# Time-shared SBUF region for the softmax phase, with low-part staging, deferred weight splits and the key/value group change reworked around it

A Trainium2 kernel in Tile, reviewed for correctness before it was run.

## The reference

~~~python
import jax, jax.numpy as jnp
from jax import lax
import numpy as np
D_MODEL = 1024
BATCH = 1
SEQ = 1024
DEPTH = 2
GRID_W = 64
CTX_LEN = 256
N_MIXERS = 2
N_Q_HEADS = 16
N_KV_HEADS = 4
HEAD_DIM = 128
ATTN_WIDTH = N_Q_HEADS * HEAD_DIM
KV_WIDTH = N_KV_HEADS * HEAD_DIM
ATTN_PROJ = 2 * ATTN_WIDTH + 2 * KV_WIDTH
WINDOW = 128
BLOCK = 128
ROPE_BASE = 10000.0
CONV_WIDTH = 2 * D_MODEL
CONV_PROJ = 3 * CONV_WIDTH
CONV_K = 31
EPS = 1e-6
kernel_name = "hybrid_swa_sink_conformer_prefix_dit"
def rmsnorm(x, g):
    xf = x.astype(jnp.float32)
    y = xf * lax.rsqrt(jnp.mean(xf * xf, axis=-1, keepdims=True) + EPS)
    return (y * g.astype(jnp.float32)).astype(x.dtype)
def layernorm(x, g, b):
    xf = x.astype(jnp.float32)
    mu = jnp.mean(xf, axis=-1, keepdims=True)
    xc = xf - mu
    y = xc * lax.rsqrt(jnp.mean(xc * xc, axis=-1, keepdims=True) + EPS)
    return (y * g.astype(jnp.float32) + b.astype(jnp.float32)).astype(x.dtype)
def modulate(h, shift, scale):
    return h * (1 + scale) + shift
def axial_rope_tables(s):
    rows = s // GRID_W
    row = jnp.repeat(jnp.arange(rows), GRID_W).astype(jnp.float32)
    col = jnp.tile(jnp.arange(GRID_W), rows).astype(jnp.float32)
    n_axis = HEAD_DIM // 4
    inv = ROPE_BASE ** (-jnp.arange(n_axis, dtype=jnp.float32) / n_axis)
    ang = jnp.concatenate([row[:, None] * inv, col[:, None] * inv], axis=-1)
    return jnp.cos(ang), jnp.sin(ang)
def apply_rope(x, cos, sin):
    half = HEAD_DIM // 2
    xf = x.astype(jnp.float32)
    x1, x2 = xf[..., :half], xf[..., half:]
    cs, sn = cos[None, :, None, :], sin[None, :, None, :]
    return jnp.concatenate([x1 * cs - x2 * sn, x2 * cs + x1 * sn], axis=-1).astype(x.dtype)
def split_heads(t, n):
    return t.reshape(t.shape[0], t.shape[1], n, HEAD_DIM)
def sink_softmax(sink_l, *parts):
    first = parts[0]
    sink_col = jnp.broadcast_to(sink_l.astype(jnp.float32)[None, :, :, None, None], first.shape[:-1] + (1,))
    p = jax.nn.softmax(jnp.concatenate([sink_col, *parts], axis=-1), axis=-1)
    out, off = [], 1
    for part in parts:
        out.append(p[..., off:off + part.shape[-1]])
        off += part.shape[-1]
    return out
def context_attention(qc, kc, vc, sink):
    b, n = qc.shape[:2]
    g = N_Q_HEADS // N_KV_HEADS
    qg = qc.reshape(b, n, N_KV_HEADS, g, HEAD_DIM)
    sc = jnp.einsum('bqhgd,bkhd->bhgqk', qg, kc, preferred_element_type=jnp.float32) * (HEAD_DIM ** -0.5)
    (p,) = sink_softmax(sink.reshape(N_KV_HEADS, g), sc)
    o = jnp.einsum('bhgqk,bkhd->bqhgd', p.astype(vc.dtype), vc)
    return o.reshape(b, n, ATTN_WIDTH)
def windowed_attention(q, k, v, kc, vc, sink):
    b, s = q.shape[:2]
    nb = s // BLOCK
    g = N_Q_HEADS // N_KV_HEADS
    scale = HEAD_DIM ** -0.5
    span = BLOCK + 2 * WINDOW
    qb = jnp.moveaxis(q.reshape(b, nb, BLOCK, N_KV_HEADS, g, HEAD_DIM), 1, 0)
    pad = ((0, 0), (WINDOW, WINDOW), (0, 0), (0, 0))
    kp = jnp.pad(k, pad)
    vp = jnp.pad(v, pad)
    qi = jnp.arange(BLOCK)[:, None]
    kj = jnp.arange(span)[None, :]
    band = jnp.abs((kj - WINDOW) - qi) <= WINDOW
    sink_l = sink.reshape(N_KV_HEADS, g)
    def block_fn(args):
        qblk, blk = args
        start = blk * BLOCK
        kw = lax.dynamic_slice_in_dim(kp, start, span, axis=1)
        vw = lax.dynamic_slice_in_dim(vp, start, span, axis=1)
        key_pos = start - WINDOW + jnp.arange(span)
        mask = band & ((key_pos >= 0) & (key_pos < s))[None, :]
        s_win = jnp.einsum('bqhgd,bkhd->bhgqk', qblk, kw, preferred_element_type=jnp.float32) * scale
        s_win = jnp.where(mask, s_win, -jnp.inf)
        s_ctx = jnp.einsum('bqhgd,bchd->bhgqc', qblk, kc, preferred_element_type=jnp.float32) * scale
        p_ctx, p_win = sink_softmax(sink_l, s_ctx, s_win)
        o = (jnp.einsum('bhgqc,bchd->bqhgd', p_ctx.astype(vc.dtype), vc)
             + jnp.einsum('bhgqk,bkhd->bqhgd', p_win.astype(vw.dtype), vw))
        return o
    out = lax.map(block_fn, (qb, jnp.arange(nb)))
    return jnp.moveaxis(out, 0, 1).reshape(b, s, ATTN_WIDTH)
def attention_layer(h_lat, h_ctx, w_in, sink, w_out, cos, sin, ctx_out):
    q_end, k_end, v_end = ATTN_WIDTH, ATTN_WIDTH + KV_WIDTH, ATTN_WIDTH + 2 * KV_WIDTH
    proj = h_lat @ w_in
    q = apply_rope(split_heads(proj[..., :q_end], N_Q_HEADS), cos, sin)
    k = apply_rope(split_heads(proj[..., q_end:k_end], N_KV_HEADS), cos, sin)
    v = split_heads(proj[..., k_end:v_end], N_KV_HEADS)
    z = proj[..., v_end:]
    if ctx_out:
        proj_c = h_ctx @ w_in
        kc = split_heads(proj_c[..., q_end:k_end], N_KV_HEADS)
        vc = split_heads(proj_c[..., k_end:v_end], N_KV_HEADS)
        oc = context_attention(split_heads(proj_c[..., :q_end], N_Q_HEADS), kc, vc, sink)
        y_ctx = (oc * jax.nn.silu(proj_c[..., v_end:])) @ w_out
    else:
        kv_c = h_ctx @ w_in[:, q_end:v_end]
        kc = split_heads(kv_c[..., :KV_WIDTH], N_KV_HEADS)
        vc = split_heads(kv_c[..., KV_WIDTH:], N_KV_HEADS)
        y_ctx = None
    o = windowed_attention(q, k, v, kc, vc, sink)
    y = (o * jax.nn.silu(z)) @ w_out
    return y, y_ctx
def conformer_conv_branch(h, w_in, b_in, dw_w, dw_b, ln_g, ln_b, w_out):
    proj = h @ w_in + b_in
    a, gl, z = jnp.split(proj, 3, axis=-1)
    u = a * jax.nn.sigmoid(gl)
    u = lax.conv_general_dilated(u, dw_w[:, None, :], window_strides=(1,),
                                 padding=[(CONV_K // 2, CONV_K // 2)],
                                 dimension_numbers=('NWC', 'WIO', 'NWC'),
                                 feature_group_count=CONV_WIDTH) + dw_b
    u = jax.nn.silu(layernorm(u, ln_g, ln_b))
    return (u * jax.nn.silu(z)) @ w_out
def setup_inputs(seed: int = 0) -> dict:
    key = jax.random.key(seed)
    ks = jax.random.split(key, 20)
    n_attn = (DEPTH + N_MIXERS - 1) // N_MIXERS
    n_conv = DEPTH // N_MIXERS
    nrm = jax.random.normal
    f32 = jnp.float32
    return {
        "x": nrm(ks[0], (BATCH, SEQ, D_MODEL), f32),
        "c": nrm(ks[1], (BATCH, D_MODEL), f32),
        "ctx": nrm(ks[2], (BATCH, CTX_LEN, D_MODEL), f32),
        "c_ctx": nrm(ks[3], (D_MODEL,), f32),
        "ada_w": nrm(ks[4], (DEPTH, D_MODEL, 3 * D_MODEL), f32) * D_MODEL ** -0.5,
        "ada_b": nrm(ks[5], (DEPTH, 3 * D_MODEL), f32) * 0.01,
        "norm_g": 1.0 + 0.01 * nrm(ks[6], (DEPTH, D_MODEL), f32),
        "attn_w_in": nrm(ks[7], (n_attn, D_MODEL, ATTN_PROJ), f32) * D_MODEL ** -0.5,
        "attn_sink": nrm(ks[8], (n_attn, N_Q_HEADS), f32) * 0.5,
        "attn_w_out": nrm(ks[9], (n_attn, ATTN_WIDTH, D_MODEL), f32) * ATTN_WIDTH ** -0.5,
        "conv_w_in": nrm(ks[10], (n_conv, D_MODEL, CONV_PROJ), f32) * D_MODEL ** -0.5,
        "conv_b_in": nrm(ks[11], (n_conv, CONV_PROJ), f32) * 0.01,
        "conv_dw_w": nrm(ks[12], (n_conv, CONV_K, CONV_WIDTH), f32) * CONV_K ** -0.5,
        "conv_dw_b": nrm(ks[13], (n_conv, CONV_WIDTH), f32) * 0.01,
        "conv_ln_g": 1.0 + 0.01 * nrm(ks[14], (n_conv, CONV_WIDTH), f32),
        "conv_ln_b": nrm(ks[15], (n_conv, CONV_WIDTH), f32) * 0.01,
        "conv_w_out": nrm(ks[16], (n_conv, CONV_WIDTH, D_MODEL), f32) * CONV_WIDTH ** -0.5,
        "final_g": 1.0 + 0.01 * nrm(ks[17], (D_MODEL,), f32),
    }
def reference(x, c, ctx, c_ctx, ada_w, ada_b, norm_g, attn_w_in, attn_sink, attn_w_out,
              conv_w_in, conv_b_in, conv_dw_w, conv_dw_b, conv_ln_g, conv_ln_b, conv_w_out, final_g):
    s = x.shape[1]
    cos, sin = axial_rope_tables(s)
    silu_c = jax.nn.silu(c)
    silu_cc = jax.nn.silu(c_ctx)
    h_ctx_stream = ctx
    for i in range(DEPTH):
        kind = i % N_MIXERS
        j = i // N_MIXERS
        ctx_out = any(l % N_MIXERS == 0 for l in range(i + 1, DEPTH))
        need_ctx_in = (kind == 0) or ctx_out
        shift, scale, gate = jnp.split((silu_c @ ada_w[i] + ada_b[i])[:, None, :], 3, axis=-1)
        h_lat = modulate(rmsnorm(x, norm_g[i]), shift, scale)
        h_ctx = None
        if need_ctx_in:
            shift_c, scale_c, gate_c = jnp.split(silu_cc @ ada_w[i] + ada_b[i], 3, axis=-1)
            h_ctx = modulate(rmsnorm(h_ctx_stream, norm_g[i]), shift_c, scale_c)
        if kind == 0:
            y, y_ctx = attention_layer(h_lat, h_ctx, attn_w_in[j], attn_sink[j], attn_w_out[j],
                                       cos, sin, ctx_out)
        else:
            conv_args = (conv_w_in[j], conv_b_in[j], conv_dw_w[j], conv_dw_b[j],
                         conv_ln_g[j], conv_ln_b[j], conv_w_out[j])
            y = conformer_conv_branch(h_lat, *conv_args)
            y_ctx = conformer_conv_branch(h_ctx, *conv_args) if ctx_out else None
        x = x + gate * y
        if ctx_out:
            h_ctx_stream = h_ctx_stream + gate_c * y_ctx
    return rmsnorm(x, final_g)
_drawn_inputs = setup_inputs
def setup_inputs(seed=0):
    import zlib
    import numpy as np
    out = dict(_drawn_inputs(seed))
    spreads = {}
    factors = {'ada_b': 5.506,
     'norm_g': 8.0,
     'attn_sink': 8.0,
     'conv_b_in': 54.106,
     'conv_dw_b': 64.0,
     'conv_ln_g': 64.0,
     'conv_ln_b': 64.0,
     'final_g': 31.974}
    for name, (base, spread) in spreads.items():
        noise = np.random.default_rng([zlib.crc32(name.encode()), seed]).standard_normal(out[name].shape)
        drawn = base * np.exp(spread * noise) if base else spread * noise
        out[name] = __import__('jax').numpy.asarray(drawn.astype(out[name].dtype))
    for name, factor in factors.items():
        out[name] = (out[name] * factor).astype(out[name].dtype)
    return out
~~~

## The kernel before

This version passed the check below.

Parts that the change does not touch are left out, as marked.

~~~python
from contextlib import ExitStack
from collections import deque
import numpy as np
import concourse.bass as bass
import concourse.tile as tile
from concourse import mybir
from concourse._compat import with_exitstack
F32 = mybir.dt.float32
F32R = mybir.dt.float32r
AF = mybir.ActivationFunctionType
ALU = mybir.AluOpType
P = 128
D = 1024
T = 1024
CT = 256
KT = D // P
NH = 16
NG = 4
HD = 128
AW = NH * HD
KW = NG * HD
CW = 2 * D
NJ = CW // P
TAPS = 31
EPS = 1e-6
SCALE = HD ** -0.5
NEG = -1.0e30
TB = T // P
ADA_FP = ((0, 0), (0, 1), (0, 2), (0, 3), (1, 0), (1, 1), (2, 0), (2, 1))
ADA_G = ()
FILL = (12, 15, 11, 12)
DEFER = 6
EARLY = 2
FIRST = 5
EARLY_ROWS = 7
EARLY_FROM = 1
KEEP = 8
BYBLOCK = 3
ZV = (1, 4, 7)
P_COST = 1.5
D_COST = 0.75
JSPLIT = 15
ZFROM = 8
EA = 2
LOWS = 5
LATE_FROM = 7
LN_AT = (1, 6, 7)
LN1_AT = ((0, 2), (1, 0), (1, 1))
class Pages:
    def __init__(self, pool, n, tag, words):
        self.pool, self.tag, self.words = pool, tag, words
        self.free_ = deque(range(n))
        self.at = {}
        self.count = 0
    def alloc(self, dt, shape=None, name="pg"):
        if not self.free_:
            raise RuntimeError(str([t[1].name for t in self.at.values()]))
        i = self.free_.popleft()
        self.count += 1
        t = self.pool.tile([P] + list(shape or [self.words]), dt, tag=f"{self.tag}{i}",
                           name=f"{name}_{self.tag}_{self.count}", bufs=1)
        self.at[id(t)] = (i, t)
        return t
    def free(self, *ts):
        for t in ts:
            i, _ = self.at.pop(id(t))
            self.free_.append(i)
class InOrder:
    def __init__(self, tc, eng):
        self.tc, self.eng, self.on = tc, eng, False
    def __getattr__(self, name):
        f = getattr(self.eng, name)
        def call(*a, **k):
            r = f(*a, **k)
            return self.tc.keep_in_program_order(r) if self.on else r
        return call
@with_exitstack
def backbone_kernel(
    ctx_stack: ExitStack,
    tc: tile.TileContext,
    x, c, ctx, c_ctx, ada_w, ada_b, norm_g, attn_w_in, attn_sink, attn_w_out,
    conv_w_in, conv_b_in, conv_dw_w, conv_dw_b, conv_ln_g, conv_ln_b, conv_w_out, final_g,
    k_cos, k_sin, k_mask, k_ident, k_sel,
    out,
):
    nc = tc.nc
    V, A, G, PE, SY = (InOrder(tc, e) for e in (nc.vector, nc.scalar, nc.gpsimd, nc.tensor, nc.sync))
    def pin(which):
        for k, e in zip("VAGPS", (V, A, G, PE, SY)):
            e.on = k in which
    PSUM = bass.MemoryType.PSUM
    cpool = ctx_stack.enter_context(tc.tile_pool(name="cpool", bufs=1))
    pgpool = ctx_stack.enter_context(tc.tile_pool(name="pages", bufs=1))
    ps = ctx_stack.enter_context(tc.tile_pool(name="ps", bufs=2, space=PSUM))
    dr = ctx_stack.enter_context(tc.tile_pool(name="dr", bufs=1, space=bass.MemoryType.DRAM))
    pg = Pages(pgpool, 45, "page", 1024)
    hp = Pages(pgpool, 6, "half", 528)
    uid = [0]
    def nm(s):
        uid[0] += 1
        return f"{s}_{uid[0]}"
    def ps_s():
        return ps.tile([P, 1024], F32, tag="s", name=nm("pss"), bufs=2)
    oflip = [0]
    def ps_o(i=None):
        if i is None:
            oflip[0] ^= 1
            i = oflip[0]
        return ps.tile([P, 512], F32, tag=f"o{i}", name=nm("pso"), bufs=1)
    def ps_g():
        return ps.tile([P, 512], F32, tag="g", name=nm("psg"), bufs=2)
    flip = [0]
# ... lines 113 to 115 left out
    def ctile(shape, dt, name):
        return cpool.tile(shape, dt, tag=name, name=name, bufs=1)
    def small(shape, dt=F32, name="sm", bufs=2):
        return cpool.tile(shape, dt, tag=f"{name}", name=nm(name), bufs=bufs)
# ... lines 120 to 123 left out
    def stt(out, in0, scalar, in1, op0, op1):
        return V.scalar_tensor_tensor(out=out, in0=in0, scalar=scalar, in1=in1, op0=op0, op1=op1)
    def split_lo(eng, lo, full, hi):
        return tt(eng, lo, full, hi.bitcast(F32), ALU.subtract)
    ident = ctile([P, P], F32, "ident")
    vt = ctile([P, P], F32, "vt")
# ... lines 130 to 143 left out
    G.memset(ones, 1.0)
    def rstd_of(ssum, n, width, between=lambda: None):
        ms = small([P, width], name=f"ms{width}")
        V.tensor_scalar(out=ms, in0=ssum, scalar1=1.0 / n, scalar2=EPS, op0=ALU.mult, op1=ALU.add)
        sq = small([P, width], name=f"sq{width}")
        act(sq, ms, AF.Sqrt)
        between()
        r = small([P, width], name=f"rr{width}")
        V.reciprocal(r, sq)
        q = small([P, width], name=f"rq{width}")
        tt(V, q, r, r, ALU.mult)
        tt(V, q, q, ms, ALU.mult)
        V.tensor_scalar(out=q, in0=q, scalar1=-0.5, scalar2=1.5, op0=ALU.mult, op1=ALU.add)
        r2 = small([P, width], name=f"r2{width}")
        tt(V, r2, r, q, ALU.mult)
        return r2
    def mm3(o, wh, wl, rh, rl, start, stop):
        PE.matmul(o, wh, rh, start=start, stop=False)
        PE.matmul(o, wh, rl, start=False, stop=False)
        PE.matmul(o, wl, rh, start=False, stop=stop)
    behind = []
    class WStream:
        def __init__(self, srcs, nraw=2, lo_eng=None, hp=False):
            self.hp = hp
            self.srcs = srcs
            self.raw, self.hl = {}, {}
            self.nl = self.ns = 0
            self.nraw = nraw
            self.lo_eng = lo_eng or (lambda i: V)
        def load(self):
            if self.nl >= len(self.srcs) or self.nl - self.ns >= self.nraw:
                return
            i = self.nl
            r = pg.alloc(F32, [KT, P], "wraw")
            SY.dma_start(out=r, in_=self.srcs[i].rearrange("(k p) n -> p k n", p=P))
            self.raw[i] = r
            self.nl += 1
        def split(self, low=None):
            if self.ns >= self.nl:
                return
            i = self.ns
            r = self.raw.pop(i)
            h, l = pg.alloc(F32R, [KT, P], "whi"), pg.alloc(F32R, [KT, P], "wlo")
            if self.hp:
                with tc.high_priority():
                    act(h, r, AF.Copy)
                    split_lo(self.lo_eng(i), l, r, h)
            else:
                ins = act(h, r, AF.Copy)
                if behind:
                    after(ins, anchor_exp)
                    after(split_lo(self.lo_eng(i), l, r, h), anchor_rec)
                elif low is not None:
                    low.append(lambda: (split_lo(self.lo_eng(i), l, r, h), pg.free(r)))
                else:
                    split_lo(self.lo_eng(i), l, r, h)
            if low is None or behind:
                pg.free(r)
            self.hl[i] = (h, l)
            self.ns += 1
        def need(self, i):
            while self.ns <= i:
                self.load()
                self.split()
            return self.hl[i]
        def done(self, i):
            pg.free(*self.hl.pop(i))
    W = attn_w_in[0]
    def wcol(c0):
        return W[:, c0:c0 + P]
    wk = [wcol(AW + g * P) for g in range(NG)]
    wv = [wcol(AW + KW + g * P) for g in range(NG)]
    chunks = []
    cidx = {}
    def add_chunk(key, src):
        cidx[key] = len(chunks)
        chunks.append(src)
    for key, src in (("k", 0), wk[0]), (("q", 0), wcol(0)), (("v", 0), wv[0]):
        add_chunk(key, src)
    for h in range(NH):
        zq = [(("z", h), wcol(AW + 2 * KW + h * P))]
        if h + 1 < NH:
            zq.insert(1 if h < 4 or h % 4 == 3 else 0, (("q", h + 1), wcol((h + 1) * P)))
        for key, src in zq:
            add_chunk(key, src)
        if h % 4 == 3 and h + 1 < NH:
            add_chunk(("k", h // 4 + 1), wk[h // 4 + 1])
            add_chunk(("v", h // 4 + 1), wv[h // 4 + 1])
    wsA = WStream(chunks, nraw=4, lo_eng=lambda i: V if i else G)
    NPR = KT // 2
    R = {}
    araw = {}
    def ada_load(pr, pages=range(4)):
        if pr not in R:
            R[pr] = hp.alloc(F32, None, "arow")
            araw[pr] = [pg.alloc(F32, [2, 2, 256], "araw") for _ in range(4)]
        for i in pages:
            for j in range(2):
                SY.dma_start(out=araw[pr][i][:, :, j],
                             in_=ada_w[0, i * 256:i * 256 + 256, j * D + pr * 256:j * D + pr * 256 + 256]
                             .rearrange("(k p) n -> p k n", p=P))
        for j in range(2 if 3 in pages else 0):
            SY.dma_start(out=R[pr][4:5, j * 256:j * 256 + 256], in_=ada_b[0:1, j * D + pr * 256:j * D + pr * 256 + 256])
    def load_rows(src, n):
        ts = [pg.alloc(F32, [1024], "x") for _ in range(n)]
        for i in range(n):
            SY.dma_start(out=ts[i], in_=src[i * P:(i + 1) * P, :])
        return ts
    zer_pg = hp.alloc(F32, None, "zer")
# ... lines 253 to 271 left out
    def idle(n):
        o = gb
        for _ in range(n):
            PE.matmul(o, zr[:, 0:P], zr, start=True, stop=True)
    cs = ctile([P, 16], F32, "cs")
    pin("PVAG")
# ... lines 278 to 284 left out
    idle(18)
    root = small([P, 1], name="root", bufs=1)
    act(root, cs[:, 0:1], AF.Square)
    act(root, root, AF.Sqrt)
# ... lines 289 to 292 left out
    def sumsq(tok, acc):
        junk = pg.alloc(F32, [1024], "junk")
        act(junk, tok, AF.Square, accum_out=acc)
        pg.free(junk)
    squares = {}
    def square(ts, which):
        n = len(ts)
        if id(ts) not in squares:
            squares[id(ts)] = small([P, n], name=f"ssx{n}", bufs=2)
        for i in which:
            sumsq(ts[i], squares[id(ts)][:, i:i + 1])
    def normalise(ts, engs, between=lambda: None):
        r = rstd_of(squares.pop(id(ts)), D, len(ts), between)
        for i in range(len(ts)):
            if engs[i] is A:
                act(ts[i], ts[i], AF.Copy, scale=r[:, i:i + 1])
            else:
                engs[i].tensor_scalar(out=ts[i], in0=ts[i], scalar1=r[:, i:i + 1], scalar2=1.0, op0=ALU.mult, op1=ALU.mult)
# ... lines 311 to 315 left out
    V.tensor_copy(cf[:, :, 0:2], csv)
    def modulated(psrc, dsts, s, b, n, lo_eng):
        f = pg.alloc(F32, [1024], "hf")
        V.tensor_scalar(out=f[:, 0:n], in0=psrc, scalar1=s, scalar2=b, op0=ALU.mult, op1=ALU.add)
# ... lines 320 to 322 left out
        pg.free(f)
    def ada_split(pr, pages=range(4)):
        for i in pages:
            if (pr, i) not in ADA_FP:
# ... lines 327 to 334 left out
    ada_o, ada_n = {}, {}
    def ada_mm(pr, pages=range(4)):
        if pr not in ada_o:
            ada_o[pr], ada_n[pr] = ps_o(0), 0
# ... lines 339 to 408 left out
    def x_mm(kt, half, acc, which):
        sl = slice(half * 512, half * 512 + 512)
        for n in which:
            w = wsA.hl[n]
            mm3(acc[n], w[0][:, kt], w[1][:, kt], Hh[kt][:, sl], Hl[kt][:, sl], kt == 0, kt == KT - 1)
    def rope_start(o, sl, pool=hp, q=A):
        qe, qs, m = (pool.alloc(F32, None, "rope") for _ in range(3))
        e, w, r = qe[:, 0:512], qs[:, 0:512], m[:, 0:512]
# ... lines 417 to 421 left out
    def rope_end(started, sl, dh, dl, eng, rest=G):
# ... lines 423 to 427 left out
        pool.free(*pgs)
    def rope(o, sl, dh, dl, eng):
        rope_end(rope_start(o, sl), sl, dh, dl, eng)
    acc0 = [sa[:, 0:512], sa[:, 512:1024], ga]
# ... lines 432 to 520 left out
    hp.free(zr_pg)
    lo, hi = slice(0, 512), slice(512, 1024)
    rk0, rq0 = rope_start(acc0[0], lo, hp, SY), rope_start(acc0[1], lo, pg, SY)
    x_mm(6, 1, acc1, range(3))
    x_mm(7, 1, acc1, range(3))
    pin("P")
    def vt_split(vf, n, dh, dl):
# ... lines 528 to 530 left out
        t3 = tp[:, 0:n].rearrange("p (a b) -> p a b", b=P)
        act(dh, t3, AF.Copy)
        split_lo(V, dl, t3, dh)
    mask_pg = pg.alloc(F32, [1024], "mask")
    mask = mask_pg[:, 0:768]
# ... lines 536 to 538 left out
    ozd = dr.tile([NH, P, T], F32, tag="ozd", name="ozd")
# ... lines 540 to 562 left out
    gd = [dr.tile([1, D], F32, tag=f"gd{i}", name=f"gd{i}") for i in range(2)]
    mod1 = ctile([P, 16], F32, "mod1")
    acc_a = mask_pg[:, 768:1024]
    ada_raw = [cpool.tile([P, n], F32, tag=t, name=t + "_raw", bufs=1)[:, 0:256]
               for t, n in (("dww", NJ * TAPS), ("wsum", NJ * 16))]
    anchor = []
    anchor_scale = []
    anchor_exp, anchor_rec = [], []
    def after(ins, anchor=anchor):
        if anchor:
            tc.add_manual_dep(ins.ins, anchor[0].ins.name, mybir.DependencyInfo(
                mybir.DependencyClass.NoSync, mybir.DependencyReason.DATA), reason="behind the softmax")
    def ada_rest():
        todo = [(l, c0) for l, c0 in [(0, 2048 + 256 * i) for i in range(4)] + [(1, 256 * i) for i in range(12)]]
# ... lines 577 to 580 left out
        load(0)
        for i, (l, c0, kt) in enumerate(todo):
            if i + 1 < len(todo):
                load(i + 1)
            raw = ada_raw[i % 2]
            if kt == 0:
                ins = V.tensor_scalar(out=acc_a, in0=raw, scalar1=cs[:, kt:kt + 1], scalar2=None, op0=ALU.mult)
            else:
                ins = stt(acc_a, raw, cs[:, kt:kt + 1], acc_a, ALU.mult, ALU.add)
            after(ins)
            after(ins, anchor_rec)
            yield
            if kt < KT - 1:
# ... lines 594 to 600 left out
            if c0 >= 2048:
                PE.matmul(o[0:1, 0:256], ones[:, 0:1], acc_a, start=True, stop=True)
                V.tensor_copy(acc_a[0:1], o[0:1, 0:256])
                SY.dma_start(out=gd[l][:, c0 - 2048:c0 - 1792], in_=acc_a[0:1])
            else:
                for b in range(2):
                    PE.matmul(o[:, b:b + 1], acc_a[:, b * P:b * P + P], ones[:, 0:1], start=True, stop=True)
                V.tensor_copy(mod1[:, c0 // P:c0 // P + 2], o[:, 0:2])
    adag = ada_rest()
    Wo = attn_w_out[0]
    Wp = conv_w_out[0]
    NK = NJ // 2
    wolA, wolC = (dr.tile([2, NK, P, 2, 512], F32, tag=n, name=n) for n in ("wolA", "wolC"))
    def pair_rows(ap, m, kk):
        return ap[kk * 256:kk * 256 + 256, m * 512:m * 512 + 512].rearrange("(a p) n -> p a n", p=P)
    def low_parts():
        items = [(pair_rows(w, m, kk), d[m, kk]) for w, d in ((Wo, wolA), (Wp, wolC)) for m in range(2) for kk in range(NK)]
        for src, dst in items:
            raw = pg.alloc(F32, [2, 512], "low")
            SY.dma_start(out=raw, in_=src)
            yield "open"
            for b in range(2):
                hi = hp.alloc(F32R, None, "lhi")
                after(act(hi[:, 0:512], raw[:, b], AF.Copy), anchor_exp)
                after(split_lo(G, raw[:, b], raw[:, b], hi[:, 0:512]), anchor_scale)
                hp.free(hi)
                if b == 0:
                    yield "open"
            SY.dma_start(out=dst, in_=raw)
            pg.free(raw)
            yield "shut"
    subs = [(h, m) for h in range(2) for m in range(2)]
    seqB = [(s, kk) for s in range(len(subs)) for kk in range(NK)]
    later = deque()
    def proj_attn():
        st, oz = {}, {}
        todo = {"load": 0, "split": 0}
        def load(i):
            s, kk = seqB[i]
            h, m = subs[s]
            w, wl = pg.alloc(F32, [2, 512], "wo"), pg.alloc(F32R, [2, 512], "wol")
            SY.dma_start(out=w, in_=pair_rows(Wo, m, kk))
            SY.dma_start(out=wl.bitcast(F32), in_=wolA[m, kk])
            st[i] = [w, wl]
            if m == 0:
                f = pg.alloc(F32, [2, 512], "ozf")
                SY.dma_start(out=f, in_=ozd[2 * kk:2 * kk + 2, :, h * 512:h * 512 + 512].rearrange("a p n -> p a n"))
                oz[(h, kk)] = f
        def split(i):
            s, kk = seqB[i]
            h, m = subs[s]
            w, wl = st[i]
            wh = pg.alloc(F32R, [2, 512], "woh")
            act(wh, w, AF.Copy)
            pg.free(w)
            st[i] = (wh, wl)
            if m == 0:
                f = oz[(h, kk)]
                oh, ol = pg.alloc(F32R, [2, 512], "ozh"), pg.alloc(F32R, [2, 512], "ozl")
                act(oh, f, AF.Copy)
                split_lo(V, ol, f, oh)
                pg.free(f)
                oz[(h, kk)] = (oh, ol)
        def ahead(i, nl, ns):
            while todo["load"] <= min(i + nl, len(seqB) - 1):
                load(todo["load"])
                todo["load"] += 1
            while todo["split"] <= min(i + ns, len(seqB) - 1):
                split(todo["split"])
                todo["split"] += 1
        def block(s, kk, b, acc, w, o):
            for e in range(2):
                lh, ll = (t[:, e, b * P:b * P + P] for t in o)
                for a, c in ((lh, w[0]), (lh, w[1]), (ll, w[0])):
                    PE.matmul(acc, a, c[:, e], start=kk == 0 and e == 0 and a is lh and c is w[0],
                              stop=kk == NK - 1 and e == 1 and a is ll)
                    yield
        for i in range(EA):
            ahead(i, 0, -1)
            yield
        ahead(0, 1, 0)
        yield
        banks = {4: ps_g(), 5: ps_g()}
        for i in range(EARLY_ROWS):
            ahead(i, EA, min(1, EARLY_ROWS - 1 - i))
            for b in range(2):
                yield from block(0, i, b, banks[4 + b], st[i], oz[(0, i)])
        yield "early"
        ta, tb = ps_s(), ps_s()
        for i in range(4):
            banks[i] = (ta, tb)[i // 2][:, i % 2 * 512:i % 2 * 512 + 512]
        held = []
        xr = None
        for i, (s, kk) in enumerate(seqB):
            h, m = subs[s]
            acc = [banks[b] for b in ((4, 5, 0, 1), (2, 3, 4, 5), (0, 1, 4, 5), (2, 0, 3, 1))[s]]
            ahead(i, EA, 0)
            if kk == 4:
                xr = [pg.alloc(F32, [2, 512], "xr") for _ in range(2)]
                for b in range(4):
                    SY.dma_start(out=xr[b // 2][:, b % 2],
                                 in_=x[0, (4 * h + b) * P:(4 * h + b + 1) * P, m * 512:m * 512 + 512])
            w, o = st.pop(i), oz[(h, kk)]
            if i >= len(seqB) - BYBLOCK:
                ahead(i, EA, 1)
                held.append((kk, w, o))
                bgA(s, kk)
                if kk == NK - 1:
                    for b in range(4):
                        for k2, w, o in held:
                            run(block(s, k2, b, acc[b], w, o))
                        evac0(s, b, acc[b], xr)
                    for k2, w, o in held:
                        pg.free(*w, *o)
                continue
            for b in range(2 if i < EARLY_ROWS else 0, 4):
                run(block(s, kk, b, acc[b], w, o))
                if b == 2:
                    ahead(i, EA, 1)
            pg.free(*w)
            if m:
                pg.free(*oz.pop((h, kk)))
            bgA(s, kk)
            if kk == NK - 1:
                for b in range(4):
                    evac0(s, b, acc[b], xr)
    x1 = {}
    def evac0(s, b, acc, xr):
# ... lines 729 to 733 left out
        if m == 0:
            x1[b] = small([P, 2], name="ssf", bufs=8)
        t, ss = x1[(m, b // 2)][:, b % 2], x1[b]
        tt(V, t, acc, gbc0[0][:, ns], ALU.mult)
# ... lines 738 to 740 left out
        SY.dma_start(out=x1d[rows, ns], in_=t)
        junk = hp.alloc(F32, None, "junk")
        act(junk[:, 0:512], t, AF.Square, accum_out=ss[:, m:m + 1])
        hp.free(junk)
        if m == 0:
            return
# ... lines 747 to 755 left out
        if b == 3:
            h2pg[h] = []
            for kt in range(KT):
                later.append(lambda h=h, kt=kt: turn_in(h, kt))
    def turn_in(h, kt):
        if kt % 2 == 0:
# ... lines 762 to 774 left out
    x1d = dr.tile([T, D], F32, tag="x1d", name="x1d")
# ... lines 776 to 798 left out
    def finish(kind, n, half, o, d):
        sl = slice(half * 512, half * 512 + 512)
        if kind in "kv" and half == 2:
            c = kvt[n][2]
            if kind == "k":
                act(c[:, 0], o[:, 0:CT], AF.Copy)
                split_lo(V, c[:, 1], o[:, 0:CT], c[:, 0])
                return None
        if kind in "qk":
            return rope(o, sl, d[0][:, sl], d[1][:, sl], G if kind == "q" and n else V)
        if kind == "z":
            act(d[:, sl], o, AF.Tanh, scale=0.5)
# ... lines 811 to 813 left out
        f = hp.alloc(F32, None, "vf")
        act(f[:, 0:w], o[:, 0:w], AF.Copy)
        def tail():
            if half == 2:
# ... lines 818 to 834 left out
    def gemm_ctx(wc, o):
        for kt in range(KT):
            h, l = (t[:, kt % 4] for t in Hc[kt // 4])
            for a, b in ((0, h), (0, l), (1, h)):
                PE.matmul(o[:, 0:CT], wc[a][:, kt], b, start=kt == 0 and a == 0 and b is h, stop=kt == KT - 1 and a == 1)
                yield
    PARTS = {"q": (0, 1), "z": (0, 1), "k": (0, 1, 2), "v": (2, 0, 1)}
    def job(key):
        kind, n = key
        i = cidx[key]
# ... lines 845 to 848 left out
        for half in PARTS[kind]:
            o = ps_g()
            gh = gemm_ctx(wc, o) if half == 2 else gemm_half(wc, half, o)
            for m, _ in enumerate(gh):
                yield
                if m == DEFER - 1 and late:
# ... lines 855 to 863 left out
        if key == ("v", NG - 1):
            for t in Hc:
                pg.free(*t)
    def run(gen):
        for _ in gen:
            pass
    fillq = deque()
    finished = set()
    def fill(n, until=None):
        while n > 0 and fillq and until not in finished:
            try:
                next(fillq[0][1])
                n -= 1
            except StopIteration:
                finished.add(fillq.popleft()[0])
    ready = set()
    def enqueue(key):
        fillq.append((key, job(key)))
    ptile = {}
    def scores(h, qb):
        g = h // 4
        q = qt[h]
        kk = kvt[g]
        c = kk[2]
        k0, k1 = max(qb - 1, 0), min(qb + 1, TB - 1)
        nw = (k1 - k0 + 1) * P
        s = ps_s()
        w0 = 512 - nw
        qsl = slice(qb * P, qb * P + P)
        ksl = slice(k0 * P, k0 * P + nw)
        for n, (a, b) in enumerate(((0, 0), (0, 1), (1, 0))):
            PE.matmul(s[:, w0:512], q[a][:, qsl], kk[b][:, ksl], start=n == 0, stop=n == 2)
            PE.matmul(s[:, 512:768], q[a][:, qsl], c[:, b], start=n == 0, stop=n == 2)
        p = pg.alloc(F32, [1024], "p")
        sc8 = small([P, 3], name="sc", bufs=6)
        nmx, l0, ri = (sc8[:, i:i + 1] for i in range(3))
        w = nw + CT
        G.tensor_copy(p[:, w:w + 1], nsink[:, h:h + 1])
        sc = dict(scale=-SCALE, scalar=nsink[:, h:h + 1], op0=ALU.add, op1=ALU.min, accum_out=nmx)
        if qb == TB - 1:
            ttr = V.tensor_tensor_reduce(
                out=p[:, 0:w].rearrange("p (a b) -> p a b", a=2),
                in0=s[:, w0:768].rearrange("p (a b) -> p a b", a=2),
                in1=mask.rearrange("p (a b) -> p a b", a=2)[:, :, 0:256],
                **sc)
        else:
            ttr = V.tensor_tensor_reduce(out=p[:, 0:w], in0=s[:, w0:768], in1=mask[:, 640 - w:640], **sc)
        anchor_exp[:] = [act(p[:, 0:w + 1], p[:, 0:w + 1], AF.Exp, bias=nmx, scale=-1.0, accum_out=l0)]
        anchor_rec[:] = [V.reciprocal(ri, l0)]
        anchor_scale[:] = [G.tensor_scalar(out=p[:, 0:w], in0=p[:, 0:w], scalar1=ri, scalar2=1.0, op0=ALU.mult, op1=ALU.mult)]
        ptile[(h, qb)] = p
    def transposes(h, qb):
        p = ptile.pop((h, qb))
        k0, k1 = max(qb - 1, 0), min(qb + 1, TB - 1)
        nb = k1 - k0 + 1
        tb = ps_s()
        ql = qb % 4
        rels = []
        for kb in range(k1, k0 - 1, -1):
            rel = 1 - (kb - qb)
            rels.append(rel)
            PE.transpose(tb[:, rel * P:(rel + 1) * P], p[:, (kb - k0) * P:(kb - k0 + 1) * P], ident)
        for i in range(2):
            PE.transpose(tb[:, (3 + i) * P:(4 + i) * P], p[:, (nb + i) * P:(nb + i + 1) * P], ident)
        pg.free(p)
        tv = tb[:, 0:640].rearrange("p (a b) -> p a b", b=P)
        for r0, r1 in (((0, 2), (3, 5)) if qb == 0 else ((1, 5),) if qb == TB - 1 else ((0, 5),)):
            b0 = 1 + ql + 4 * r0
            bs = slice(b0, b0 + 4 * (r1 - r0 - 1) + 1, 4)
            act(pthi[:, bs], tv[:, r0:r1], AF.Copy)
            anchor[:] = [split_lo(V, ptlo[:, bs], tv[:, r0:r1], pthi[:, bs])]
    def pv(h, half):
        g = h // 4
        while ("z", h, half) not in ready:
            fill(1)
        c, vh, vl = kvt[g][2:5]
        o = ps_o()
        q0 = half * 4
        work = [(*(c[:, n, i * P:i * P + P] for n in (2, 3)), slice(13 + 4 * i, 17 + 4 * i), slice(0, 512)) for i in range(2)]
        for kb in range(max(q0 - 1, 0), min(q0 + 4, TB - 1) + 1):
            qa, qz = max(kb - 1, q0), min(kb + 1, q0 + 3)
            b0 = 1 + 4 * (1 - (kb - qa)) + (qa - q0)
            n = qz - qa + 1
            if n == 1 and kb > qa:
                work.append((vh[:, kb], vl[:, kb], slice(0, 5, 4), slice(256, 512)))
            elif n == 1:
                work.append((vh[:, kb], vl[:, kb], slice(9, 22, 12), slice(0, 256)))
            else:
                work.append((vh[:, kb], vl[:, kb], slice(b0, b0 + 5 * (n - 1) + 1, 5),
                             slice((qa - q0) * P, (qz - q0 + 1) * P)))
        for n, (a, b, ps_, os_) in enumerate(work):
            last = n == len(work) - 1
            PE.matmul(o[:, os_], a, pthi[:, ps_], start=n == 0, stop=False)
            PE.matmul(o[:, os_], a, ptlo[:, ps_], start=False, stop=False)
            PE.matmul(o[:, os_], b, pthi[:, ps_], start=False, stop=last)
        sl = slice(half * 512, half * 512 + 512)
        oz = hp.alloc(F32, None, "oz")
# ... lines 961 to 963 left out
        if half:
            pg.free(zt.pop(h))
            pg.free(*qt.pop(h))
    d0 = [target(kind, 0) for kind in "kqv"]
    tails = [finish("v", 0, 0, acc0[2], d0[2])]
# ... lines 969 to 971 left out
    o = ps_o(0)
    run(gemm_ctx(wsA.hl[0], o))
    rope_end(rk0, lo, *(t[:, lo] for t in d0[0]), V, V)
    tails.append(finish("v", 0, 1, acc1[2], d0[2]))
    rope_end(rq0, lo, *(t[:, lo] for t in d0[1]), V, V)
    rq1 = rope_start(acc1[1], hi, pg, SY)
    finish("k", 0, 2, o, d0[0])
    rk1 = rope_start(acc1[0], hi, hp, SY)
    o = ps_o(1)
    run(gemm_ctx(wsA.hl[2], o))
    tails.append(finish("v", 0, 2, o, d0[2]))
    rope_end(rq1, hi, *(t[:, hi] for t in d0[1]), V, V)
    rope_end(rk1, hi, *(t[:, hi] for t in d0[0]), V, V)
    for i in range(3):
        wsA.done(i)
    wsA.nraw = 2
    wsA.load()
    load_vecs()
    fill(6)
    tails[0]()
    fill(3)
    scores(0, 0)
    tails[1]()
    fill(3)
    tails[2]()
    fill(3)
    scores(0, 1)
    fill(4)
    steps = [(h, qb) for h in range(NH) for qb in range(TB)]
    lows = low_parts()
    lstate = ["shut"]
    pvq = deque()
    for _ in range(2):
        next(adag)
    for i, (h, qb) in enumerate(steps):
        if i == 3:
            turn_vecs()
            behind.append(1)
        if qb == 0:
            for n in (() if h % 4 == 3 else (h + 1,) if h % 4 or not h else (h, h + 1)):
                for key in ((("z", n), ("q", n + 1)) if n < 4 or n % 4 == 3 else (("q", n + 1), ("z", n))):
                    if key[1] < NH:
                        enqueue(key)
        if (h, qb) == (NH - 1, EARLY_FROM):
            run(lows)
            for _ in range(EA + 1):
                next(projA)
            fillq.append((("wo", 0), early_proj()))
        if lstate[0] == "open" or h and (h % 4 < 3 or qb < LOWS):
            lstate[0] = next(lows, "shut")
        nxt = steps[i + 1] if i + 1 < len(steps) else None
        regroup = nxt and nxt[1] == 0 and nxt[0] % 4 == 0
        ahead = steps[i + 2] if i + 2 < len(steps) else None
        if ahead and ahead[1] == 0:
            fill(1000, ("q", h + 1))
        if ahead and ahead[0] // 4 == h // 4:
            scores(*ahead)
        if not regroup:
            fill(FILL[0 if h < 4 else 1 if h % 4 == 0 else 2 if h < 12 else 3])
        if pvq:
            pv(*pvq.popleft())
        if regroup:
            g = nxt[0] // 4
            old = kvt[g - 1]
            run(job(("k", g)))
            transposes(h, qb)
            run(job(("v", g)))
            pv(h, 1)
            pg.free(*old)
            scores(*nxt)
            vlate.pop(g)()
            scores(*ahead)
            continue
        transposes(h, qb)
        if qb % 4 == 3:
            pvq.append((h, qb // 4))
        for _ in range(2 if qb == 1 or qb == 6 and h % 2 else 1):
            next(adag, None)
    while pvq:
        fill(12)
        pv(*pvq.popleft())
    behind.clear()
    fill(1000)
    pg.free(*kvt[NG - 1])
    pg.free(mask_pg)
    def gate_rows(i):
        t = pg.alloc(F32, [1024], "gate")
        SY.dma_start(out=t, in_=gd[i].partition_broadcast(P).rearrange("p o d -> p (o d)"))
        return t
    for _ in adag:
        pass
    stt(mod1[:, 8:16], mod1[:, 8:16], 1.0, vt[:, 104:112], ALU.add, ALU.mult)
    gbc0.append(gate_rows(0))
    dwr = pg.alloc(F32, [1024], "dwr"), pg.alloc(F32, [1024], "dwr")
# ... lines 1066 to 1077 left out
    for q in range(4):
        later.append(lambda q=q: turn_taps(q))
    W1 = conv_w_in[0]
    border = []
# ... lines 1082 to 1089 left out
    boff = {"a": 0, "gl": 16, "z": 32}
    wsB = WStream(hp=True, lo_eng=lambda i: V if i % 3 == 0 and i > 3 else G, srcs=[W1[:, off[k] + j * P:off[k] + (j + 1) * P] for k, j in border])
    zsd = dr.tile([NJ, P, T], F32, tag="zsd", name="zsd")
    ubuf, usbuf = [], []
    for t in ("pthi", "ptlo"):
        f = cpool.tile([P, 5, 528], F32, tag=t, name=nm("ubuf"), bufs=1)
# ... lines 1096 to 1108 left out
    conv = {}
    dq, pq = deque(), deque()
    vsum = []
    def v2(ap):
        return ap.rearrange("p (a b) -> p a b", b=256)
    def conv_dve(j, n0, n1):
# ... lines 1115 to 1119 left out
        else:
            acc = ps_s()
            e, sm = acc[:, 0:n], acc[:, 512:512 + n]
        while st["us"] is None:
            yield
        off = n0 - st["n0"]
        us = st["us"]
        last = first_sub[0] if n0 == 256 else None
        def chain(ins):
            nonlocal last
            if last is not None:
                tc.add_manual_dep(ins.ins, last.ins.name, mybir.DependencyInfo(
                    mybir.DependencyClass.NoSync, mybir.DependencyReason.DATA), reason="interleave")
            last = ins
        for i in range(16):
            w = dww[:, j, 2 * i:2 * i + 1]
# ... lines 1136 to 1147 left out
            yield
        while not st["done"]:
            yield
        o = st["odd"]
# ... lines 1152 to 1198 left out
    budget = {"d": 0.0, "p": 0.0}
    def pump(q, key, dt, cost):
        budget[key] = min(budget[key] + dt, 30.0)
        while q and budget[key] >= cost:
# ... lines 1203 to 1205 left out
            except StopIteration:
                q.popleft()
    def advance(dt):
        pump(pq, "p", dt, P_COST)
        pump(dq, "d", dt, D_COST)
# ... lines 1211 to 1458 left out
    def proj_out():
        todo = {"load": 0, "split": 0, "g": 0}
        def ahead(i, nl, ns, ng):
            while todo["load"] <= min(i + nl, len(seqB) - 1):
                w_load(todo["load"])
# ... lines 1464 to 1479 left out
        for i, (s, kk) in enumerate(seqB):
# ... lines 1481 to 1488 left out
            gh = [gst[(h, 2 * kk + e)] for e in range(2)]
            def block(b, part=None, kk=kk, wh=wh, wl=wl, gh=gh, acc=acc):
                if isinstance(acc[b], list) and part is None:
                    for part in range(2):
# ... lines 1493 to 1600 left out
_INS = ["x", "c", "ctx", "c_ctx", "ada_w", "ada_b", "norm_g", "attn_w_in", "attn_sink", "attn_w_out",
        "conv_w_in", "conv_b_in", "conv_dw_w", "conv_dw_b", "conv_ln_g", "conv_ln_b", "conv_w_out", "final_g"]
_OUTS = [((1, T, D), "float32")]
def kernel(**inputs):
# ... lines 1605 to 1609 left out
    for name, a in named:
        arrays[f"in_{name}_dram"] = np.ascontiguousarray(a)
        args.append(nc.dram_tensor(f"in_{name}_dram", a.shape, mybir.dt.from_np(a.dtype), kind="ExternalInput").ap())
    for i, (shape, dtype) in enumerate(_OUTS):
        dt = mybir.dt.from_np(np.dtype(dtype))
        args.append(nc.dram_tensor(f"out_{i}_dram", shape, dt, kind="ExternalOutput").ap())
# ... lines 1616 to 1620 left out
~~~

## The change

Three of the 45 page slots become a region that is reopened per phase. It holds three pages for short-lived tiles at the start, three 642-word probability tiles plus two half pages during attention, and three pages again afterwards. Low-part staging moves from full pages to half pages with two loads in flight. The low halves of streamed weights are emitted behind the softmax work, and the group change frees old keys, context and values in two steps so that 42 pages suffice.

~~~diff
--- before.py
+++ after.py
@@ -25,8 +25,9 @@
 EPS = 1e-6
 SCALE = HD ** -0.5
 NEG = -1.0e30
 TB = T // P
+BRIEF = ("araw", "x", "junk", "hf", "rope", "arow")
 ADA_FP = ((0, 0), (0, 1), (0, 2), (0, 3), (1, 0), (1, 1), (2, 0), (2, 1))
 ADA_G = ()
 FILL = (12, 15, 11, 12)
 DEFER = 6
@@ -46,26 +47,35 @@
 LATE_FROM = 7
 LN_AT = (1, 6, 7)
 LN1_AT = ((0, 2), (1, 0), (1, 1))
 class Pages:
-    def __init__(self, pool, n, tag, words):
-        self.pool, self.tag, self.words = pool, tag, words
-        self.free_ = deque(range(n))
+    def __init__(self, tag, words):
+        self.tag, self.words = tag, words
+        self.free_ = deque()
+        self.first = deque()
         self.at = {}
         self.count = 0
+    def add(self, pool, n, tag, first=False):
+        slots = [(pool, f"{tag}{i}", first) for i in range(n)]
+        (self.first if first else self.free_).extend(slots)
+        return slots
+    def drop(self, slots):
+        for slot in slots:
+            (self.first if slot[2] else self.free_).remove(slot)
     def alloc(self, dt, shape=None, name="pg"):
-        if not self.free_:
+        own = self.first if name in BRIEF and self.first else self.free_ or self.first
+        if not own:
             raise RuntimeError(str([t[1].name for t in self.at.values()]))
-        i = self.free_.popleft()
+        slot = own.popleft()
         self.count += 1
-        t = self.pool.tile([P] + list(shape or [self.words]), dt, tag=f"{self.tag}{i}",
-                           name=f"{name}_{self.tag}_{self.count}", bufs=1)
-        self.at[id(t)] = (i, t)
+        t = slot[0].tile([P] + list(shape or [self.words]), dt, tag=slot[1],
+                         name=f"{name}_{self.tag}_{self.count}", bufs=1)
+        self.at[id(t)] = (slot, t)
         return t
     def free(self, *ts):
         for t in ts:
-            i, _ = self.at.pop(id(t))
-            self.free_.append(i)
+            slot, _ = self.at.pop(id(t))
+            (self.first if slot[2] else self.free_).append(slot)
 class InOrder:
     def __init__(self, tc, eng):
         self.tc, self.eng, self.on = tc, eng, False
     def __getattr__(self, name):
@@ -92,10 +102,22 @@
     cpool = ctx_stack.enter_context(tc.tile_pool(name="cpool", bufs=1))
     pgpool = ctx_stack.enter_context(tc.tile_pool(name="pages", bufs=1))
     ps = ctx_stack.enter_context(tc.tile_pool(name="ps", bufs=2, space=PSUM))
     dr = ctx_stack.enter_context(tc.tile_pool(name="dr", bufs=1, space=bass.MemoryType.DRAM))
-    pg = Pages(pgpool, 45, "page", 1024)
-    hp = Pages(pgpool, 6, "half", 528)
+    pg, hp, pp = Pages("page", 1024), Pages("half", 528), Pages("prob", 642)
+    pg.add(pgpool, 42, "page")
+    hp.add(pgpool, 6, "half")
+    stage = [None, []]
+    def swap(name, *kinds):
+        if stage[0] is not None:
+            for pages, slots in stage[1]:
+                pages.drop(slots)
+            stage[0].close()
+        stage[0] = ExitStack()
+        pool = stage[0].enter_context(tc.tile_pool(name=name, bufs=1, reuse_waits="tile"))
+        stage[1] = [(pages, pages.add(pool, n, f"{name}{k}", first)) for k, (pages, n, first) in enumerate(kinds)]
+        ctx_stack.callback(lambda s=stage[0]: s.close())
+    swap("front", (pg, 3, True))
     uid = [0]
     def nm(s):
         uid[0] += 1
         return f"{s}_{uid[0]}"
@@ -160,9 +182,9 @@
     def mm3(o, wh, wl, rh, rl, start, stop):
         PE.matmul(o, wh, rh, start=start, stop=False)
         PE.matmul(o, wh, rl, start=False, stop=False)
         PE.matmul(o, wl, rh, start=False, stop=stop)
-    behind = []
+    behind, put_off = [], deque()
     class WStream:
         def __init__(self, srcs, nraw=2, lo_eng=None, hp=False):
             self.hp = hp
             self.srcs = srcs
@@ -181,8 +203,10 @@
         def split(self, low=None):
             if self.ns >= self.nl:
                 return
             i = self.ns
+            while put_off:
+                put_off.popleft()()
             r = self.raw.pop(i)
             h, l = pg.alloc(F32R, [KT, P], "whi"), pg.alloc(F32R, [KT, P], "wlo")
             if self.hp:
                 with tc.high_priority():
@@ -191,21 +215,23 @@
             else:
                 ins = act(h, r, AF.Copy)
                 if behind:
                     after(ins, anchor_exp)
-                    after(split_lo(self.lo_eng(i), l, r, h), anchor_rec)
+                    put_off.append(lambda: (after(split_lo(self.lo_eng(i), l, r, h)), pg.free(r)))
                 elif low is not None:
                     low.append(lambda: (split_lo(self.lo_eng(i), l, r, h), pg.free(r)))
                 else:
                     split_lo(self.lo_eng(i), l, r, h)
-            if low is None or behind:
+            if low is None and not behind:
                 pg.free(r)
             self.hl[i] = (h, l)
             self.ns += 1
         def need(self, i):
             while self.ns <= i:
                 self.load()
                 self.split()
+            while put_off:
+                put_off.popleft()()
             return self.hl[i]
         def done(self, i):
             pg.free(*self.hl.pop(i))
     W = attn_w_in[0]
@@ -613,23 +639,25 @@
     wolA, wolC = (dr.tile([2, NK, P, 2, 512], F32, tag=n, name=n) for n in ("wolA", "wolC"))
     def pair_rows(ap, m, kk):
         return ap[kk * 256:kk * 256 + 256, m * 512:m * 512 + 512].rearrange("(a p) n -> p a n", p=P)
     def low_parts():
-        items = [(pair_rows(w, m, kk), d[m, kk]) for w, d in ((Wo, wolA), (Wp, wolC)) for m in range(2) for kk in range(NK)]
-        for src, dst in items:
-            raw = pg.alloc(F32, [2, 512], "low")
-            SY.dma_start(out=raw, in_=src)
-            yield "open"
-            for b in range(2):
+        items = [(w[kk * 256 + e * P:kk * 256 + e * P + P, m * 512:m * 512 + 512], d[m, kk, :, e])
+                 for w, d in ((Wo, wolA), (Wp, wolC)) for m in range(2) for kk in range(NK) for e in range(2)]
+        got, held = deque(), []
+        for i in range(len(items) + 2):
+            if i >= 2:
+                raw, dst = got.popleft()
                 hi = hp.alloc(F32R, None, "lhi")
-                after(act(hi[:, 0:512], raw[:, b], AF.Copy), anchor_exp)
-                after(split_lo(G, raw[:, b], raw[:, b], hi[:, 0:512]), anchor_scale)
-                hp.free(hi)
-                if b == 0:
-                    yield "open"
-            SY.dma_start(out=dst, in_=raw)
-            pg.free(raw)
-            yield "shut"
+                after(act(hi[:, 0:512], raw, AF.Copy), anchor_exp)
+                after(split_lo(G, raw, raw, hi[:, 0:512]), anchor_scale)
+                SY.dma_start(out=dst, in_=raw)
+                hp.free(hi, held.pop(0))
+            if i < len(items):
+                held.append(hp.alloc(F32, None, "low"))
+                raw = held[-1][:, 0:512]
+                SY.dma_start(out=raw, in_=items[i][0])
+                got.append((raw, items[i][1]))
+            yield
     subs = [(h, m) for h in range(2) for m in range(2)]
     seqB = [(s, kk) for s in range(len(subs)) for kk in range(NK)]
     later = deque()
     def proj_attn():
@@ -650,16 +678,21 @@
             s, kk = seqB[i]
             h, m = subs[s]
             w, wl = st[i]
             wh = pg.alloc(F32R, [2, 512], "woh")
-            act(wh, w, AF.Copy)
+            ins = act(wh, w, AF.Copy)
+            if behind:
+                after(ins, anchor_exp)
             pg.free(w)
             st[i] = (wh, wl)
             if m == 0:
                 f = oz[(h, kk)]
                 oh, ol = pg.alloc(F32R, [2, 512], "ozh"), pg.alloc(F32R, [2, 512], "ozl")
-                act(oh, f, AF.Copy)
-                split_lo(V, ol, f, oh)
+                ins = act(oh, f, AF.Copy)
+                low = split_lo(V, ol, f, oh)
+                if behind:
+                    after(ins, anchor_exp)
+                    after(low)
                 pg.free(f)
                 oz[(h, kk)] = (oh, ol)
         def ahead(i, nl, ns):
             while todo["load"] <= min(i + nl, len(seqB) - 1):
@@ -893,9 +926,9 @@
         ksl = slice(k0 * P, k0 * P + nw)
         for n, (a, b) in enumerate(((0, 0), (0, 1), (1, 0))):
             PE.matmul(s[:, w0:512], q[a][:, qsl], kk[b][:, ksl], start=n == 0, stop=n == 2)
             PE.matmul(s[:, 512:768], q[a][:, qsl], c[:, b], start=n == 0, stop=n == 2)
-        p = pg.alloc(F32, [1024], "p")
+        p = pp.alloc(F32, None, "p")
         sc8 = small([P, 3], name="sc", bufs=6)
         nmx, l0, ri = (sc8[:, i:i + 1] for i in range(3))
         w = nw + CT
         G.tensor_copy(p[:, w:w + 1], nsink[:, h:h + 1])
@@ -924,15 +957,17 @@
             rels.append(rel)
             PE.transpose(tb[:, rel * P:(rel + 1) * P], p[:, (kb - k0) * P:(kb - k0 + 1) * P], ident)
         for i in range(2):
             PE.transpose(tb[:, (3 + i) * P:(4 + i) * P], p[:, (nb + i) * P:(nb + i + 1) * P], ident)
-        pg.free(p)
+        pp.free(p)
         tv = tb[:, 0:640].rearrange("p (a b) -> p a b", b=P)
         for r0, r1 in (((0, 2), (3, 5)) if qb == 0 else ((1, 5),) if qb == TB - 1 else ((0, 5),)):
             b0 = 1 + ql + 4 * r0
             bs = slice(b0, b0 + 4 * (r1 - r0 - 1) + 1, 4)
             act(pthi[:, bs], tv[:, r0:r1], AF.Copy)
             anchor[:] = [split_lo(V, ptlo[:, bs], tv[:, r0:r1], pthi[:, bs])]
+        while put_off:
+            put_off.popleft()()
     def pv(h, half):
         g = h // 4
         while ("z", h, half) not in ready:
             fill(1)
@@ -989,8 +1024,9 @@
     load_vecs()
     fill(6)
     tails[0]()
     fill(3)
+    swap("prob", (pp, 3, False), (hp, 2, False))
     scores(0, 0)
     tails[1]()
     fill(3)
     tails[2]()
@@ -998,9 +1034,8 @@
     scores(0, 1)
     fill(4)
     steps = [(h, qb) for h in range(NH) for qb in range(TB)]
     lows = low_parts()
-    lstate = ["shut"]
     pvq = deque()
     for _ in range(2):
         next(adag)
     for i, (h, qb) in enumerate(steps):
@@ -1016,10 +1051,10 @@
             run(lows)
             for _ in range(EA + 1):
                 next(projA)
             fillq.append((("wo", 0), early_proj()))
-        if lstate[0] == "open" or h and (h % 4 < 3 or qb < LOWS):
-            lstate[0] = next(lows, "shut")
+        if h and (h % 4 < 3 or qb < LOWS) and i % 3:
+            next(lows, None)
         nxt = steps[i + 1] if i + 1 < len(steps) else None
         regroup = nxt and nxt[1] == 0 and nxt[0] % 4 == 0
         ahead = steps[i + 2] if i + 2 < len(steps) else None
         if ahead and ahead[1] == 0:
@@ -1032,22 +1067,29 @@
             pv(*pvq.popleft())
         if regroup:
             g = nxt[0] // 4
             old = kvt[g - 1]
+            pg.free(*old[0:2])
             run(job(("k", g)))
             transposes(h, qb)
-            run(job(("v", g)))
+            new = job(("v", g))
+            for _ in range(22):
+                next(new)
             pv(h, 1)
-            pg.free(*old)
+            pg.free(*old[2:])
+            run(new)
             scores(*nxt)
+            scores(*ahead)
             vlate.pop(g)()
-            scores(*ahead)
             continue
         transposes(h, qb)
         if qb % 4 == 3:
             pvq.append((h, qb // 4))
-        for _ in range(2 if qb == 1 or qb == 6 and h % 2 else 1):
+        for _ in range(2 if qb == 1 or qb == 6 and h % 2 or qb in (4, 6) and 4 <= h < 12 else 1):
             next(adag, None)
+    swap("back", (pg, 3, False))
+    while put_off:
+        put_off.popleft()()
     while pvq:
         fill(12)
         pv(*pvq.popleft())
     behind.clear()
~~~

## The check

The check is the build for the chip, then a run in the instruction-level simulator with its race detector on. The run must end, and the outputs must be finite and agree with the reference within bounds. The ways it can end:

A. it passes
B. a data race: two accesses to the same memory (SBUF, PSUM or DRAM) that nothing orders, a PSUM bank conflict among them
C. a semaphore race: a wait that different increments can meet, or an increment or clear that is not ordered with a wait and can change what the wait sees
D. deadlock or hang: instructions wait on each other for ever, whether the build finds the cycle, the simulator stops, or the run times out
E. NaN or inf turns up in an output or on the way
F. wrong values: finite, but they differ from the reference by more than the check allows
G. a read of memory that was never written or still holds another tile's data, or an access out of bounds
H. the build refuses the kernel: no space, an operand or instruction that the hardware rules do not allow, or a check of the builder such as low-precision accumulation
I. the chip stops the program with an error

## The review, before the run

**Region size.** The front and back phases need 3 × 4096 = 12288 bytes per partition. The middle phase needs 3 × 2568 + 2 × 2112 bytes, which is 12000 after padding each tile to 32 bytes, so it fits. The stage pool is the last SBUF pool opened in the shown code, so closing and reopening it is last-in, first-out. Tags such as `prob00` and `prob10` do not collide. The late `s.close()` callbacks of the front and middle phases act on already emptied stacks.

**Ordering across a swap.** The first write of `p` is `G.tensor_copy(p[:, w:w+1], nsink[:, h:h+1])`, which could become ready early. It must not take bytes that front tiles still need, and only the pool hand-over, here with `reuse_waits="tile"`, ensures that. Every front tile's accesses precede the swap in program order, so the required waits point backwards and form no cycle.

**Slots free at a swap.** `drop` raises if a slot is still in use.
- At `swap("prob", ...)` the three front slots should hold only `BRIEF` tiles. Both page-based ropes have passed `rope_end`. A long-lived tile gets a front slot only if all 42 others are taken.
- At `swap("back", ...)` the last `transposes` has freed the last `p`, and `run(lows)` has emptied `held`. No shown half-page user stays open there.

**Probability tiles.** The widest use is w + 1 = 641 of 642 words. `scores(*ahead)` runs two steps ahead, so three tiles are live. At a group change one is live, it is freed, and two are made. Words past w are never read after the exponent.

**Half pages.** `low_parts` holds two loads plus one transient `lhi`. Adding three rope tiles and a value tile stays within 8. The `hp.free(hi, held.pop(0))` follows the store. The addresses `d[m, kk, :, e]` and rows `kk * 256 + e * P` match the old pair layout. The 64 items are complete once `run(lows)` has run, before `projA` reads its half of them.

**Deferred splits.** `put_off` captures per-call locals. It is drained in `split`, in `need` before returning the pair, and after each `transposes`, so a job that uses `need` sees `l` written first. The raw page is freed inside the lambda, once on each path. The weight stream with `hp=True` starts after `behind.clear()`.

**Added ordering edges.** Each new `after` names an earlier instruction on the same engine: A behind the exponent, V behind the low split, G behind the scale. None replaces a data dependency, so program order stays a valid schedule.

**Group change.** Old keys are freed after all scores of that group have been issued. The value job is stopped after 22 yields of its 24-matmul context part. `pv(h, 1)` then reads old context and values before `old[2:]` is freed. The open accumulation sits in a `g` bank while `pv` uses an `o` bank. The Trainium skill's PSUM page limits a first matmul's clear to its own bank, so the sum survives. Each `scores` call finishes with its `s` tile before the next needs a slot.

**Page count, the least trusted place.** Near (15, 7) the early projection can hold seven split rows of 4 pages, plus 3 and 2 loaded ahead, which is 33. Five key/value pages, two for q, one for z and the mask bring this to 42, which is exactly what exists before the next swap. The old version had room for two more at that step, since only one `p` was live. If row 8 is loaded before that swap, one hidden long-lived page would raise the `RuntimeError` in `alloc`. By the visible counts it just fits, and the next swap restores three pages.

**Other points.** Faster `adag` stepping only drains a generator sooner, and `next(adag, None)` tolerates its end. No arithmetic changes, so NaN or drift is unlikely.

Chances: A 70%, B 4%, C 1%, D 8%, E 1%, F 3%, G 3%, H 9%, I 1%.

Forecast: A.

## The result

The version passed the check.

## An earlier try

An earlier version of this change read memory that it had not written, or went out of bounds:

~~~text
RuntimeError: Attempt to read data for sbuf tensor wlo_page_172_2745 (id: 362) accessed memory that's potentially conflicting with
  - wraw_page_157_2225 (line 70, id: 314)
~~~

From that version to this one:

~~~diff
--- before.py
+++ after.py
@@ -223,18 +223,20 @@
                     split_lo(self.lo_eng(i), l, r, h)
             if low is None and not behind:
                 pg.free(r)
             self.hl[i] = (h, l)
             self.ns += 1
         def need(self, i):
             while self.ns <= i:
                 self.load()
                 self.split()
+            while put_off:
+                put_off.popleft()()
             return self.hl[i]
         def done(self, i):
             pg.free(*self.hl.pop(i))
     W = attn_w_in[0]
     def wcol(c0):
         return W[:, c0:c0 + P]
     wk = [wcol(AW + g * P) for g in range(NG)]
     wv = [wcol(AW + KW + g * P) for g in range(NG)]
     chunks = []
~~~

## Which parts matter

Each of these was run through the same check:

- the change without its part at lines 195 to 631 (from `after(split_lo(self.lo_eng(i), l, r, h), anchor_rec)`) of the kernel before: passed the check

## Why

**Deferred low halves.** This is the riskiest place, and the earlier try decides it. Once `behind` is set, the attention stream's `split` only queues the write of `l`, with `put_off.append(lambda: (after(split_lo(self.lo_eng(i), l, r, h)), pg.free(r)))`. A matmul traced on the pair before that lambda runs reads a page that `l` has never written.

The earlier try lacked only the drain in `need`. It stopped on a read of `wlo_page_172_2745`, whose bytes could still belong to `wraw_page_157_2225`. The drains in `split` and after `transposes` were already there and were not enough.

The group change shows why they can fall short. There `run(new)` finishes one job and the `continue` skips `transposes`, so the next step's `fill` can start the next job with no `transposes` between them, and the next `split` may come only after the new job's first matmuls. The final code empties the queue before `return self.hl[i]`. Which read tripped the earlier try is not shown: the message names no reader, and the head of `job` is left out.

**Raw page.** The lambda frees `r` after tracing its last read, and `if low is None and not behind:` prevents a second free. With the old condition `low is None or behind`, the page would be freed at once and again in the lambda, where `self.at.pop` has no entry left (not run).

**Run with a part left out.** Lines 195 to 631 cover the queueing, the `need` drain and the new `low_parts`. With the old code there, the rest passed. The other drains then find an empty queue, and the new caller still steps the old generator with `next(lows, None)`. The stage swaps, 42 pages and the reworked group change therefore hold without those parts. In that run a staged low part took a full page from the 42, so until `run(lows)` there was room for it, with no raw page held back by a deferred split.

**Page peak.** In the early projection at head 15, seven split rows take 28 pages. Row 7 is loaded with 3 and row 8 with 2, since its `m` is 1. Keys, values and context take 5, q takes 2, z 1 and the mask 1, which makes 42. `run(lows)` comes before this point, so neither version stages low parts in pages here. If row 8 is loaded before `swap("back", ...)` adds three pages, one more live page would raise the `RuntimeError` in `alloc` (not run); the shown code does not settle on which side of that swap it falls. Both passing builds show the peak fits. They do not show that it is exactly 42.

**Swaps.** `drop` removes each slot from a free list, so a slot still held would fail the build. `BRIEF` steers short-lived tiles into the front slots. The regions need 12288 and about 12000 bytes per partition. The hand-over of bytes rests on closing the pool; `reuse_waits="tile"` is the setting used here. Its exact rule is not shown, and no run varies it.

**Group change.** `pg.free(*old[0:2])` is safe because `scores(*ahead)` runs two steps ahead: the old group's last scores were issued at step (h, 5), so the old keys have had their last read. Context and values go only after `pv(h, 1)`.

At the pause, 22 of the 24 context matmuls have been traced and one of the two `g` banks is open. `pv` contains `fill(1)`, which could take `g` banks. For these heads `("z", h)` is queued ahead of `("q", h + 1)`, and the latter was forced to finish a step earlier, so that loop should not run. Reversing that order could put a later `g` tile behind the open one (not run).

**Low staging.** `held` and `got` are both first in, first out, and 64 items in 66 trips leave nothing behind. `run(lows)` precedes the first `next(projA)`, so both scratch arrays are stored before they are loaded.

## On a chip

No run on a chip is shown. The Trainium skill's GPSIMD page says that consecutive Pool instructions do not order the eight cores against one another. The Pool subtract in `low_parts` works partition by partition, so by the code it should not depend on such an order, but the timing of the reused region on hardware stays untested.

## The review in hindsight

The forecast was right. The step that decided it was: "It is drained in `split`, in `need` before returning the pair, and after each `transposes`, so a job that uses `need` sees `l` written first." The earlier try confirms that, with the low halves deferred, the other two drains alone were not enough.

The review rested its conclusion on `need`, which was right, but did not show a path on which only that drain helps. Following `run(new)` and the `continue` at the group change into the next step's `fill`, with no `transposes` in between, could have shown one. It named the page count as the least trusted place. Its sum of 42 checks against the code, and both passing builds bear out that the peak fits, but the fault in this change's history lay in the deferred write.

There is one real gap. For the accumulation left open at the group change, it argued only that `pv` uses an `o` bank. It did not look at the `fill(1)` inside `pv`, which could have taken `g` banks. The order in which `z` and `q` jobs are queued closes that suspicion.

## What to carry to other kernels

When a write is moved into a queue of deferred calls, list every place that hands the tile to a reader and make the queue drain there. Draining at a regular point of the main loop was not enough in the earlier try. Free the source buffer in the same deferred call that traces its last read. When a page pool shrinks, add up the live pages at the busiest trip, and count allocations made ahead as well.
